# A change to a kernel

A Trainium2 kernel in Tile. Each change is traced through the code before it is run; then its result is given, and at the end why.

## The inputs

From the reference program:

~~~python
D_MODEL = 1024
BATCH = 1
SEQ = 512
DEPTH = 1
HEAD_DIM = 64
N_FOX_HEADS = 8
N_DIL_HEADS = 8
FOX_WIDTH = N_FOX_HEADS * HEAD_DIM
DIL_WIDTH = N_DIL_HEADS * HEAD_DIM
MIX_WIDTH = FOX_WIDTH + DIL_WIDTH
IN_WIDTH = 3 * FOX_WIDTH + N_FOX_HEADS + 3 * DIL_WIDTH
DILATION_PATTERNS = ((128, 1), (512, 4), (2048, 16))
Q_BLOCK = 128
RMS_EPS = 1e-6
NEG_INF = -1e30
PEER_HEADS = 8
PEER_NKEYS = 128
PEER_EXPERTS = PEER_NKEYS * PEER_NKEYS
PEER_TOPK = 16
PEER_QDIM = 256
PEER_HALF = PEER_QDIM // 2
PEER_CHUNK = 128
N_RET_HEADS = 8
RET_HEAD_DIM = D_MODEL // N_RET_HEADS
RET_WIDTH = N_RET_HEADS * RET_HEAD_DIM
RET_CHUNK = 128
ROPE_BASE = 10000.0
CONV_WIDTH = D_MODEL
CONV_GROUPS = 8
CONV_K = 3
FFN_HIDDEN = -(-8 * D_MODEL // (3 * 256)) * 256
EPS = 1e-6
N_MOD = 6
IN_SPLITS = [RET_WIDTH, RET_WIDTH, RET_WIDTH, RET_WIDTH,
             CONV_WIDTH, CONV_WIDTH, CONV_WIDTH,
             D_MODEL, D_MODEL]
IN_COLS = sum(IN_SPLITS)
_drawn_inputs = setup_inputs
def setup_inputs(seed=0):
    out = dict(first_inputs(seed))
    for name, value in second_inputs(seed + 1).items():
        if name != "x":
            out[name + "_2"] = value
    return out
def setup_inputs(seed=0):
    import zlib
    import numpy as np
    out = dict(_drawn_inputs(seed))
    spreads = {}
    factors = {'b_forget': 23.696,
     'ada_b_2': 3.128,
     'norm_mix_g_2': 8.0,
     'ret_w_out_2': 2.751,
     'norm_ffn_g_2': 64.0,
     'final_norm_g_2': 7.828}
    for name, (base, spread) in spreads.items():
        noise = np.random.default_rng([zlib.crc32(name.encode()), seed]).standard_normal(out[name].shape)
        drawn = base * np.exp(spread * noise) if base else spread * noise
        out[name] = __import__('jax').numpy.asarray(drawn.astype(out[name].dtype))
    for name, factor in factors.items():
        out[name] = (out[name] * factor).astype(out[name].dtype)
    return out
~~~

## The kernel

This version passes the check below. Parts that the changes do not touch are left out, as marked.

~~~python
from contextlib import ExitStack, contextmanager
import numpy as np
import concourse.bass as bass
import concourse.tile as tile
from concourse import mybir
from concourse._compat import with_exitstack
F32 = mybir.dt.float32
F32R = mybir.dt.float32r
BF16 = mybir.dt.bfloat16
I32 = mybir.dt.int32
U32 = mybir.dt.uint32
AF = mybir.ActivationFunctionType
OP = mybir.AluOpType
AX = mybir.AxisListType
T = 512
D = 1024
KD = 8
NTB = 4
NH = 8
HD = 64
HB = 22
NEXP = 16384
EPS = 1e-6
NEG = -1e30
LOW = -3.0e38
FP16 = mybir.dt.float16
ND = 3
GT = ND * 128
GSCALE = 2.0 ** 14
LEAD = 34
FAR = 20
NA = 5
LQ = (3,)
LU = (3,)
MT = 3
PACE = 1.0
ME = 8
MG = 1
GB = 8
VT = 3
NROW = 3
CAND = [(a, 16 // (a + 1)) for a in range(16)]
NCAND = sum(n for _, n in CAND)
def f32(ap):
    return ap.bitcast(F32)
def some(ap, s):
    return ap.rearrange("p (b t) -> p b t", t=128)[:, s]
ALL = slice(0, 4)
HALF = (slice(0, 2), slice(2, 4))
TAIL = (slice(0, 4, 3), slice(1, 3))
class Stats:
    def __init__(self, b):
        self.b = b
        self.ps = b.bank("at", "st")
        self.sum = b.tmp.tile([128, T], F32, tag="sum", bufs=1, name="sum")
        self.first = True
    def add(self, k, x, s=ALL):
        b, nc = self.b, self.b.nc
        sq = self.sum if k == 0 else b.tmp.tile([128, T], F32, tag="sq", bufs=2, name="sq")
        nc.scalar.activation(some(sq, s), some(x, s), AF.Square)
        if 0 < k < KD - 1:
            nc.vector.tensor_tensor(some(self.sum, s), some(self.sum, s), some(sq, s), OP.add)
        if k >= KD - 2:
            src = sq if k == KD - 1 else self.sum
            for tb in range(NTB)[s]:
                nc.tensor.matmul(self.ps[:, tb:tb + 1], lhsT=src[:, tb * 128:tb * 128 + 128], rhs=b.mean_w,
                                 start=self.first, stop=k == KD - 1, skip_group_check=True)
                self.first = False
    def mean(self, s=ALL):
        return self.ps[:, s]
class Builder:
    def __init__(self, ctx, tc, a, out):
        self.nc = tc.nc
        self.tc = tc
        self.a = a
        self.out = out
        ep = ctx.enter_context
        self.const = ep(tc.tile_pool(name="const", bufs=1))
        dram = ep(tc.tile_pool(name="dram", bufs=1, space=bass.MemoryType.DRAM))
        self.dr = {"negc": dram.tile([8, T], F32, name="negc_d"),
                   "gates": dram.tile([128, GT // 16, 128, 16], F32, name="gates_d"),
                   "gel": dram.tile([FAR, 128, GT], F32, name="gel_d")}
        self.big = ep(tc.tile_pool(name="big", bufs=1))
        self.w = ep(tc.tile_pool(name="w", bufs=3))
    @contextmanager
    def phase(self, name, slots, t2, banks, small=2):
        self.nt2, self.banks = t2, banks
        with ExitStack() as s:
            if slots:
                self.act = s.enter_context(self.tc.tile_pool(name="act" + name, bufs=slots, reuse_waits="tile"))
            self.tmp = s.enter_context(self.tc.tile_pool(name="tmp" + name, bufs=2, reuse_waits="tile"))
            self.small = s.enter_context(self.tc.tile_pool(name="small" + name, bufs=small, reuse_waits="tile"))
            self.psp = s.enter_context(self.tc.tile_pool(name="ps" + name, bufs=1, space=bass.MemoryType.PSUM, reuse_waits="tile"))
            yield
    def bank(self, tag, name, shape=(128, 512)):
        return self.psp.tile(list(shape), F32, tag=tag, bufs=self.banks[tag], name=name)
    def slot(self, shape, dt, name):
        return self.act.tile(shape, dt, tag="slot", name=name)
    def mm(self, name="mm"):
        return self.bank("mm", name)
    def t2(self, name, dt=F32, shape=(128, 512)):
        return self.tmp.tile(list(shape), dt, tag="t2", bufs=self.nt2, name=name)
    def wload(self, src, shape, low=None, to=None):
        nc = self.nc
        ws = self.w.tile(shape, F32, tag="ws", bufs=4, name="ws")
        nc.sync.dma_start(ws, src)
        wh, wl = to or (self.w.tile(shape, F32R, tag=n, bufs=3, name=n) for n in ("wh", "wl"))
        nc.scalar.activation(wh, ws, AF.Copy)
        (low or nc.vector).tensor_tensor(wl, ws, f32(wh), OP.subtract)
        return wh, wl
    def mm3(self, out, wh, wl, xh, xl, first, last):
        mm = self.nc.tensor.matmul
        mm(out, lhsT=wh, rhs=xh, start=first, stop=False)
        mm(out, lhsT=wh, rhs=xl, start=False, stop=False)
        mm(out, lhsT=wl, rhs=xh, start=False, stop=last)
    def proj_chunk(self, out, src, xh, xl, nk=KD, per=None, low=None):
        per = per or nk
        for k0 in range(0, nk, per):
            n = min(per, nk - k0)
            wh, wl = self.wload(src[:, k0:k0 + n, :], [128, n, 128], low)
            for k in range(n):
                self.mm3(out, wh[:, k], wl[:, k], xh[:, k0 + k], xl[:, k0 + k],
                         k0 + k == 0, k0 + k == nk - 1)
    def proj_nat(self, dst, src, xh, xl, copy, tags, tbs=range(NTB)):
        mm = self.nc.tensor.matmul
        acc = [self.bank(t, "nat") for t in tags]
        for b in range(4):
            wh, wl = self.wload(src[b], [128, 2, 512])
            for tb, o in zip(tbs, acc):
                t = slice(tb * 128, tb * 128 + 128)
                for j in range(2):
                    k = 2 * b + j
                    mm(o, lhsT=xh[:, k, t], rhs=wh[:, j], start=k == 0, stop=False)
                    mm(o, lhsT=xh[:, k, t], rhs=wl[:, j], start=False, stop=False)
                    mm(o, lhsT=xl[:, k, t], rhs=wh[:, j], start=False, stop=k == KD - 1)
            if b < 3:
                yield
        for tb, o in zip(tbs, acc):
            copy(tb, dst[:, tb], o)
        yield
    def split(self, hi, lo, src):
        self.nc.scalar.activation(hi, src, AF.Copy)
        self.nc.vector.tensor_tensor(lo, src, f32(hi), OP.subtract)
    def rsqrt(self, ms, name, eps=EPS):
        nc = self.nc
        v, w, y, t = (self.small.tile(list(ms.shape), F32, name=f"{name}{i}") for i in range(4))
        nc.vector.tensor_scalar(v, ms, float(eps), None, op0=OP.add)
        nc.vector.tensor_scalar(t.bitcast(I32), v.bitcast(I32), 1, None, op0=OP.logical_shift_right)
        nc.vector.tensor_scalar(y.bitcast(I32), t.bitcast(I32), -1.0, float(0x5F3759DF), op0=OP.mult, op1=OP.add)
        nc.vector.tensor_scalar(w, v, -0.5, None, op0=OP.mult)
        for _ in range(3):
            nc.vector.tensor_tensor(t, y, y, OP.mult)
            nc.vector.tensor_tensor(t, t, w, OP.mult)
            nc.vector.scalar_tensor_tensor(y, t, 1.5, y, op0=OP.add, op1=OP.mult)
        return y
    def spread(self, r, p=None):
        n = r.shape[1]
        if p is None:
            p = self.bank("at", "spread", (128, 4, 128))
        for i in range(n):
            self.nc.tensor.transpose(p[:, i], r[:, i:i + 1].to_broadcast([128, 128]), self.ident)
        return p[:, :n]
    def consts(self):
        nc, a, c = self.nc, self.a, self.const
        self.hT = self.big.tile([128, KD, T], F32, name="hT")
        self.xh = self.big.tile([128, KD, T], F32R, name="xh")
        self.xl = self.big.tile([128, KD, T], F32R, name="xl")
        self.xt = self.big.tile([128, D], F32, name="xt")
        self.mean_w = c.tile([128, 1], F32, name="mean_w")
        nc.vector.memset(self.mean_w, 1.0 / D)
        self.vec = c.tile([128, a["vecs"].shape[1]], F32, name="vec")
        nc.scalar.dma_start(self.vec, a["vecs"])
        self.ones1 = c.tile([128, 1], F32, name="ones1")
        nc.vector.memset(self.ones1, 1.0)
        o = self.a["vec_off"]
        self.v = {n: self.vec[:, o[n]:o[n] + w] for n, w in self.a["vec_w"].items()}
    def consts2(self):
        nc, a, c = self.nc, self.a, self.const
        self.ident = c.tile([128, 128], F32, name="ident")
        nc.sync.dma_start(self.ident, a["k_ident"])
        tri = c.tile([128, 128], F32, name="tri")
        nc.sync.dma_start(tri, a["k_tri"])
        self.bf = c.tile([8, 1], F32, name="bf")
        nc.sync.dma_start(self.bf, a["b_forget"])
        self.identb = c.tile([128, 128], BF16, name="identb")
        nc.vector.tensor_copy(self.identb, self.ident)
        self.tri = c.tile([128, 128], BF16, name="trib")
        nc.vector.tensor_copy(self.tri, tri)
    def ada(self, j):
        nc, a = self.nc, self.a
        if j == 0:
            self.cs = self.const.tile([128, KD], F32, name="cs")
            nc.scalar.activation(self.cs, self.v["c"], AF.Silu)
            self.mod = self.const.tile([128, 48], F32, name="mod")
        acc = self.tmp.tile([128, D], F32, tag="fa", bufs=2, name="ada")
        for k in range(KD):
            w = self.w.tile([128, D], F32, tag="ws", bufs=4, name="ws")
            nc.sync.dma_start(w, a["ada_w"][j, k])
            f = self.cs[:, k:k + 1]
            if k == 0:
                nc.scalar.activation(acc, w, AF.Copy, scale=f)
            elif k < NA:
                nc.vector.scalar_tensor_tensor(acc, w, f, acc, op0=OP.mult, op1=OP.add)
            else:
                nc.scalar.activation(w, w, AF.Copy, scale=f)
                nc.gpsimd.tensor_tensor(acc, acc, w, OP.add)
        p = self.bank("pt", "adaps")
        for m in range(8):
            nc.tensor.matmul(p[:, m:m + 1], lhsT=acc[:, m * 128:m * 128 + 128], rhs=self.ones1,
                             start=True, stop=True)
        nc.vector.tensor_tensor(self.mod[:, j * 8:j * 8 + 8], p[:, 0:8],
                                self.v["ada_b"][:, j * 8:j * 8 + 8], OP.add)
        if j == 5:
            self.gs = self.const.tile([128, 16], F32, name="gs")
            for i, (g, sc) in enumerate((("norm_mix_g", 1), ("norm_ffn_g", 4))):
                nc.vector.scalar_tensor_tensor(self.gs[:, i * 8:i * 8 + 8], self.mod[:, sc * 8:sc * 8 + 8], 1.0,
                                               self.v[g], op0=OP.add, op1=OP.mult)
    def norm_split(self, s, g, r, shift=None, each=None, p=None):
        nc = self.nc
        rs = self.spread(r, p)
        for k in range(KD):
            xh, xl = some(self.xh[:, k], s), some(self.xl[:, k], s)
            y = some(self.t2("y"), slice(0, r.shape[1]))
            nc.vector.scalar_tensor_tensor(y, some(self.hT[:, k], s), g[:, k:k + 1], rs, op0=OP.mult, op1=OP.mult)
# ... lines 225 to 232 left out
            if shift is None or k % 2:
                (nc.gpsimd if k % 2 else nc.vector).tensor_tensor(xl, y, f32(xh), OP.subtract)
            if each:
                each(k, y)
    def proj_halves(self, outs, srcs, mid):
        w = [self.wload(i, [128, KD, 128], self.nc.gpsimd) for i in srcs]
        for h in range(2):
            if h:
                mid()
            t = slice(256 * h, 256 * h + 256)
            for o, (wh, wl) in zip(outs, w):
                for k in range(KD):
                    self.mm3(o[:, t], wh[:, k], wl[:, k], self.xh[:, k, t], self.xl[:, k, t], k == 0, k == KD - 1)
    def attention(self):
# ... lines 247 to 252 left out
        r = self.const.tile([128, NTB], F32, name="r1")
# ... lines 254 to 257 left out
        for b in range(4):
# ... lines 259 to 263 left out
            if b == 3:
                self.consts2()
                for k in range(KD):
                    st.add(k, self.hT[:, k])
                nc.vector.tensor_copy(r, self.rsqrt(st.mean(), "n1"))
            next(half[0])
        for _ in range(2):
            next(half[1])
        self.norm_split(ALL, g, r)
        for _ in half[1]:
            pass
        mh = self.slot([128, KD, T], F32R, "mixh")
        ml = self.slot([128, KD, T], F32R, "mixl")
        qk = self.qk(0)
        p = self.mm("fg")
        self.proj_chunk(p, a["w_in_t"][16], xh, xl)
        self.forget(p)
        for c in range(8):
            ahead = self.qk(c + 1) if c < 7 else None
            self.heads(c, *qk, v, mh, ml)
            qk = ahead
            if 1 <= c <= 6:
                self.ada(c - 1)
        self.half1 = self.const.tile([128, 2], F32, name="half1")
        def after(h, st):
            r = self.rsqrt(st.mean(HALF[h]), "n2")
            if h == 0:
                self.norm_split(HALF[0], self.v["norm2_g"], r)
            else:
                nc.vector.tensor_copy(self.half1, r)
        self.resid(a["w_out"], mh, ml, ("mm", "mm"), after)
    def qk(self, c):
        nc, a, xh, xl = self.nc, self.a, self.xh, self.xl
        kind = c // 4
        ks, qh, ql = ([self.tmp.tile([128, T], F32R, tag=f"{n}{i}", name=n) for i in range(2)]
                      for n in ("ks", "qh", "ql"))
        p = self.mm("q")
        self.proj_chunk(p, a["w_in_t"][8 * kind + c % 4], xh, xl)
        for i in range(2):
            u = p[64 * i:64 * i + 64]
            nc.gpsimd.memset(f32(ql[i][64:128]), 0.0)
            nc.scalar.activation(qh[i][0:64], u, AF.Copy, scale=HD ** -0.5)
            nc.scalar.activation(qh[i][64:128], u, AF.Copy, scale=HD ** -0.5)
            nc.vector.scalar_tensor_tensor(ql[i][0:64], u, HD ** -0.5, f32(qh[i][0:64]),
                                           op0=OP.mult, op1=OP.subtract)
        p = self.mm("k")
        self.proj_chunk(p, a["w_in_t"][8 * kind + 4 + c % 4], xh, xl)
        for i in range(2):
            u = p[64 * i:64 * i + 64]
            nc.scalar.activation(ks[i][0:64], u, AF.Copy)
            nc.vector.tensor_tensor(ks[i][64:128], u, f32(ks[i][0:64]), OP.subtract)
        return ks, qh, ql
    def heads(self, c, ks, qh, ql, v, mh, ml):
        nc, a = self.nc, self.a
        fox = c < 4
        den = self.small.tile([128, NTB, 2], F32, name="den")
        o = self.bank("o", "o", (128, NTB, 2, HD))
        bias = []
        for i in range(2):
            h = 2 * (c % 4) + i
            b = self.tmp.tile([128, T], F32, tag="bias", bufs=3, name="bias")
            if fox:
                nc.sync.dma_start(b, self.dr["negc"][h].partition_broadcast(128))
            else:
                nc.sync.dma_start(b, a["k_dil"][:, h])
            bias.append(b)
        for tb in range(NTB):
            n = 128 * (tb + 1)
            w = max(n, 256)
            t = slice(tb * 128, n)
            for i in range(2):
                s = self.bank("at", "s")
                nc.tensor.matmul(s[:, :w], lhsT=qh[i][:, t], rhs=ks[i][:, :w], start=True, stop=False)
                nc.tensor.matmul(s[:, :w], lhsT=ql[i][:, t], rhs=ks[i][:, :w], start=False, stop=not fox)
                if fox:
                    nc.tensor.matmul(s[:, t], lhsT=self.identb, rhs=self.tri, start=False, stop=True)
                b = bias[i][:, :n] if fox else bias[i][:, 512 - n:]
                e = self.tmp.tile([128, T], F32, tag="e", bufs=4, name="e")
                m = self.small.tile([128, 1], F32, tag="m", bufs=4, name="m")
                nc.vector.tensor_tensor_reduce(e[:, :n], s[:, :n], b, scale=-1.0, scalar=3.0e38,
                                               op0=OP.add, op1=OP.min, accum_out=m)
                nc.scalar.activation(e[:, :n], e[:, :n], AF.Exp, bias=m, scale=-1.0, accum_out=den[:, tb, i:i + 1])
                pt = self.bank("pt", "pt", (128, 4, 128))
                for sb in range(tb + 1):
                    nc.tensor.transpose(pt[:, sb], e[:, sb * 128:sb * 128 + 128], self.ident)
                pts = self.tmp.tile([128, 4, 128], F32, tag="pts", bufs=3, name="pts")
                if i:
                    nc.vector.tensor_copy(pts[:, :tb + 1], pt[:, :tb + 1])
                else:
                    nc.scalar.activation(pts[:, :tb + 1], pt[:, :tb + 1], AF.Copy)
                for sb in range(tb + 1):
                    nc.tensor.matmul(o[:, tb, i], lhsT=pts[:, sb],
                                     rhs=v[:, sb, (2 * c + i) * HD:(2 * c + i + 1) * HD],
                                     start=sb == 0, stop=sb == tb)
        rd = self.small.tile([128, NTB, 2], F32, name="rd")
        nc.vector.reciprocal(rd, den)
        mix = self.tmp.tile([128, NTB, 2, HD], F32, tag="mix", bufs=1, name="mix")
        nc.vector.tensor_tensor(mix, o, rd[:, :, :, None].to_broadcast([128, NTB, 2, HD]), OP.mult)
        p = self.bank("pt", "mt")
        for tb in range(NTB):
            nc.tensor.transpose(p[:, tb * 128:tb * 128 + 128], mix[:, tb].rearrange("p i d -> p (i d)"), self.ident)
        self.split(mh[:, c], ml[:, c], p)
    def resid(self, w, xh, xl, tags, after, gate=None):
        nc = self.nc
        st = Stats(self)
        def add(m, p, t, s):
            h = self.hT[:, m, t]
            if gate is None:
                nc.vector.tensor_tensor(h, p[:, t], h, OP.add)
            else:
                nc.vector.scalar_tensor_tensor(h, p[:, t], gate[:, m:m + 1], h, op0=OP.mult, op1=OP.add)
            st.add(m, self.hT[:, m], s)
        n = KD - len(tags)
        for m in range(n):
            p = self.mm("res")
            self.proj_chunk(p, w[m], xh, xl)
            add(m, p, slice(0, T), ALL)
        keep = self.slot([128, KD - n, 2, KD, 128], F32R, "wlast")
        ws = [self.wload(w[m], [128, KD, 128], to=(keep[:, m - n, 0], keep[:, m - n, 1])) for m in range(n, KD)]
        ps = [self.bank(t, "res") for t in tags]
        for h in range(2):
            t = slice(256 * h, 256 * h + 256)
            for m in range(n, KD):
                p, (wh, wl) = ps[m - n], ws[m - n]
                for k in range(KD):
                    self.mm3(p[:, t], wh[:, k], wl[:, k], xh[:, k, t], xl[:, k, t], k == 0, k == KD - 1)
                add(m, p, t, HALF[h])
            after(h, st)
    def forget(self, p):
        nc = self.nc
        f1, f2 = (self.tmp.tile([8, 2, T], F32, tag="fa", bufs=2, name="fg") for _ in range(2))
        z, m, e, u = f1[:, 0], f1[:, 1], f2[:, 0], f2[:, 1]
        nc.vector.tensor_scalar(z, p[0:8], self.bf, None, op0=OP.add)
        nc.vector.scalar_tensor_tensor(m, z, -1.0, z, op0=OP.mult, op1=OP.min)
        nc.scalar.activation(e, m, AF.Exp)
        nc.vector.tensor_scalar(u, e, 1.0, None, op0=OP.add)
        nc.vector.tensor_scalar(m, u, 1.0, None, op0=OP.subtract)
        nc.vector.tensor_tensor(e, e, m, OP.subtract)
        nc.vector.reciprocal(m, u)
        nc.vector.tensor_tensor(e, e, m, OP.mult)
        nc.scalar.activation(m, u, AF.Ln)
        nc.vector.tensor_tensor(e, e, m, OP.add)
        nc.vector.scalar_tensor_tensor(e, z, 0.0, e, op0=OP.min, op1=OP.subtract)
        nc.vector.memset(z, 1.0)
        nc.vector.tensor_tensor_scan(u, z, e, 0.0, op0=OP.mult, op1=OP.add)
        nc.vector.tensor_scalar(z, u, -1.0, None, op0=OP.mult)
        nc.scalar.dma_start(self.dr["negc"], z)
    def queries(self):
        nc, a = self.nc, self.a
        xh, xl = self.xh, self.xl
        xp = {}
        def xt(k, y):
            if k % 4 == 0:
                xp[0] = self.bank("at", "xt")
            nc.tensor.transpose(xp[0][:, k % 4 * 128:k % 4 * 128 + 128], y[:, 1], self.ident)
            if k % 4 == 3:
                nc.scalar.activation(self.xt[:, k // 4 * 512:k // 4 * 512 + 512], xp[0], AF.Copy)
        self.ef = self.big2.tile([128, NTB, 8, 16], F32, name="ef")
        self.g = self.big2.tile([128, NTB, 8, 16], F32, name="g")
        pend = None
        for c in range(16):
            if c % 4 == 0:
                tv = self.small.tile([128, 4, NTB, 16], F32, name="tv")
                ti = self.small.tile([128, 4, NTB, 16], U32, name="ti")
            if c == 0:
                ps = [self.mm("q") for _ in range(3)]
                self.proj_halves(ps, [a["wq"][i] for i in range(3)],
                                 lambda: self.norm_split(HALF[1], self.v["norm2_g"], self.half1, each=xt))
            if c < 3:
                p = ps[c]
            else:
                p = self.mm("q")
                self.proj_chunk(p, a["wq"][c], xh, xl, low=nc.vector if c % 4 in LQ else nc.gpsimd)
            q = self.t2("qc")
            nc.scalar.activation(q, p, AF.Copy)
            sk = self.tmp.tile([128, 128], F32, tag="sk", bufs=3, name="sk")
            nc.sync.dma_start(sk, a["subkeys"][c])
            s = self.bank("at", "sp", (128, 4, 128))
            for tb in range(NTB):
                nc.tensor.matmul(s[:, tb], lhsT=q[:, tb * 128:tb * 128 + 128], rhs=sk,
                                 start=True, stop=True)
            sc = self.tmp.tile([128, 4, 128], F32, tag="sc", bufs=3, name="sc")
            nc.scalar.activation(sc, s, AF.Copy)
            for tb in range(NTB):
                self.top16(sc[:, tb], tv[:, c % 4, tb], ti[:, c % 4, tb])
            self.more(nc.vector if c % 4 in LU else nc.gpsimd)
            if pend is not None:
                next(pend, None)
            if c % 4 == 3:
                pend = self.level2(c // 4, tv, ti)
        for _ in pend:
            for _ in range(MT):
                self.more(nc.gpsimd)
    def level2(self, grp, tv, ti):
        nc = self.nc
        tf = self.small.tile([128, 4, NTB, 16], F32, name="tf")
        nc.scalar.activation(tf, ti, AF.Copy)
        v = tv.rearrange("p (h q) t k -> p h q t k", q=2)
        x = tf.rearrange("p (h q) t k -> p h q t k", q=2)
        x1 = self.small.tile([128, 2, NTB, 16], F32, name="x1")
        nc.scalar.activation(x1, x[:, :, 0], AF.Copy, scale=128.0)
        cand = self.small.tile([128, 2, NTB, NCAND], F32, name="cand")
        cidx = self.small.tile([128, 2, NTB, NCAND], F32, name="cidx")
        o = 0
        for i, n in CAND:
            sh = [128, 2, NTB, n]
            nc.vector.tensor_tensor(cand[:, :, :, o:o + n], v[:, :, 1, :, 0:n],
                                    v[:, :, 0, :, i:i + 1].to_broadcast(sh), OP.add)
            nc.gpsimd.tensor_tensor(cidx[:, :, :, o:o + n], x[:, :, 1, :, 0:n],
                                    x1[:, :, :, i:i + 1].to_broadcast(sh), OP.add)
            o += n
        yield
        cv = self.small.tile([128, 2, NTB, 16], F32, name="cv")
        ci = self.small.tile([128, 2, NTB, 16], U32, name="ci")
        cf = self.small.tile([128, 2, NTB, 16], FP16, name="cf")
        for h in range(2):
            for tb in range(NTB):
                self.top16(cand[:, h, tb], cv[:, h, tb], ci[:, h, tb])
            nc.scalar.activation(cf[:, h], ci[:, h], AF.Copy)
        e = self.small.tile([128, 2, NTB, 16], F32, name="ex")
        nc.vector.tensor_tensor(e, cv, cv[:, :, :, 0:1].to_broadcast([128, 2, NTB, 16]), OP.subtract)
        nc.scalar.activation(e, e, AF.Exp)
        yield
        for h in range(2):
            for tb in range(NTB):
                oh = self.tmp.tile([128, NCAND, 16], FP16, tag="oh", bufs=3, name="oh")
                nc.vector.tensor_tensor(oh, self.iotac, cf[:, h, tb, None, :].to_broadcast([128, NCAND, 16]),
                                        OP.is_equal)
                ov = self.tmp.tile([128, NCAND, 16], F32, tag="ov", bufs=2, name="ov")
                (nc.vector if grp == 3 and tb % 2 else nc.gpsimd).tensor_tensor(ov, oh, cidx[:, h, tb, :, None].to_broadcast([128, NCAND, 16]), OP.mult)
                nc.vector.tensor_reduce(self.ef[:, tb, 2 * grp + h], ov.rearrange("p c k -> p k c"),
                                        axis=AX.X, op=OP.add)
            if h == 0:
                yield
        z = self.small.tile([128, 2, NTB], F32, name="z")
        nc.vector.tensor_reduce(z, e, axis=AX.X, op=OP.add)
        nc.vector.reciprocal(z, z)
        nc.vector.tensor_tensor(self.g[:, :, 2 * grp:2 * grp + 2].rearrange("p t h k -> p h t k"), e,
                                z[:, :, :, None].to_broadcast([128, 2, NTB, 16]), OP.mult)
    def top16(self, s, v, i):
        nc = self.nc
        n = s.shape[-1]
        nc.vector.max(v[:, 0:8], s)
        nc.vector.max_index(i[:, 0:8], v[:, 0:8], s)
        r = self.small.tile([128, 128], F32, tag="rest", bufs=2, name="rest")
        nc.vector.match_replace(r[:, :n], v[:, 0:8], s, LOW)
        nc.vector.max(v[:, 8:16], r[:, :n])
        nc.vector.max_index(i[:, 8:16], v[:, 8:16], r[:, :n])
    def gates(self):
        nc = self.nc
        eu = self.small.tile([128, NTB, 128], U32, bufs=1, name="eu")
        nc.vector.tensor_copy(eu, self.ef.rearrange("p t h k -> p t (h k)"))
        self.eidx = self.big2.tile([128, 128], U32, name="eidx")
        nc.vector.tensor_copy(self.eidx, eu[:, NTB - 1])
        self.gt = self.big2.tile([128, 128], F32, name="gt")
        nc.vector.tensor_copy(self.gt, self.g[:, NTB - 1].rearrange("p h k -> p (h k)"))
        iu = self.small.tile([128, 2, ND, 128], U32, bufs=1, name="iu")
        nc.vector.tensor_scalar(iu[:, 0], eu[:, :ND], 7, None, op0=OP.logical_shift_right)
        nc.vector.tensor_scalar(iu[:, 1], eu[:, :ND], 127, None, op0=OP.bitwise_and)
        iff = self.small.tile([128, 2, ND, 128], F32, bufs=1, name="iff")
        nc.vector.tensor_copy(iff, iu)
        iT = [self.small.tile([128, GT], FP16, bufs=1, name=f"iT{j}") for j in range(2)]
        gT = [self.small.tile([128, GT], FP16, bufs=1, name=f"gT{j}") for j in range(2)]
        for j in range(3):
            p = self.bank("at", "it")
            for tb in range(ND):
                src = iff[:, j, tb] if j < 2 else self.g[:, tb].rearrange("p h k -> p (h k)")
                nc.tensor.transpose(p[:, tb * 128:tb * 128 + 128], src, self.ident)
            if j < 2:
                nc.scalar.activation(iT[j], p[:, :GT], AF.Copy)
            else:
                nc.scalar.activation(gT[0], p[:, :GT], AF.Copy, scale=GSCALE)
                nc.vector.scalar_tensor_tensor(gT[1], p[:, :GT], GSCALE, gT[0], op0=OP.mult, op1=OP.subtract)
        for c in range(GT // 16):
            gs = self.tmp.tile([128, 128, 16], F32, tag="gs", bufs=2, name="gst")
            for q in range(2):
                t0 = 16 * c + 8 * q
                o = [self.tmp.tile([128, 128, 8], FP16, tag=f"o{j}", name=f"o{j}") for j in range(4)]
                def bc(x):
                    return x[:, None, t0:t0 + 8].to_broadcast([128, 128, 8])
                nc.vector.tensor_tensor(o[0], self.iota8, bc(iT[0]), OP.is_equal)
                nc.vector.tensor_tensor(o[1], self.iota8, bc(iT[1]), OP.is_equal)
                nc.vector.tensor_tensor(o[2], o[1], bc(gT[0]), OP.mult)
                nc.gpsimd.tensor_tensor(o[3], o[1], bc(gT[1]), OP.mult)
                for w in range(2):
                    p = self.bank("g", "gp", (128, 4, 128))
                    for t in range(4):
                        i = 4 * w + t
                        nc.tensor.matmul(p[:, t], lhsT=o[0][:, :, i], rhs=o[2][:, :, i], start=True, stop=False)
                        nc.tensor.matmul(p[:, t], lhsT=o[0][:, :, i], rhs=o[3][:, :, i], start=False, stop=True)
                    nc.scalar.activation(gs[:, :, 8 * q + 4 * w:8 * q + 4 * w + 4],
                                         p.rearrange("p t i -> p i t"), AF.Copy, scale=1.0 / GSCALE)
            nc.sync.dma_start(self.gd[:, c], gs)
            if c % MG == 0:
                self.more()
    def more(self, low=None):
        i = self.un
        if i - FAR >= min(128, self.vn + LEAD):
            return
        self.un += 1
        j = i - FAR if i >= FAR else 128 - FAR + i
        h = self.gel.tile([128, GT], F32, tag="gel", bufs=LEAD, name="gel")
        if i < 128:
            self.upart(j, h, low)
        if i < FAR:
            self.nc.sync.dma_start(self.dr["gel"][i], h)
            return
        if i >= 128:
            self.nc.sync.dma_start(h, self.dr["gel"][i - 128])
        self.hid[j] = h
    def upart(self, j, h, low):
        nc = self.nc
        wh, wl = self.wload(self.a["u_blk"][j], [128, KD, 128], low)
        p = self.pu.tile([128, GT], F32, tag="u", bufs=2, name="up")
        for k in range(KD):
            self.mm3(p, wh[:, k], wl[:, k], self.xh[:, k, :GT], self.xl[:, k, :GT], k == 0, k == KD - 1)
        nc.scalar.activation(h, p, AF.Gelu)
    def vprep(self, j, low):
        nc = self.nc
        if j % GB == 0:
            self.gr = self.tmp.tile([128, GT // 16, GB, 16], F32, tag="gr", bufs=2, name="gr")
            nc.sync.dma_start(self.gr, self.gd[:, :, j:j + GB, :])
        w = self.hid.pop(j)
        wv = w.rearrange("p (c t) -> p c t", t=16)
        nc.vector.tensor_tensor(wv, wv, self.gr[:, :, j % GB], OP.mult)
        ah = self.tmp.tile([128, GT], F32R, tag="ah", bufs=VT, name="ah")
        al = self.tmp.tile([128, GT], F32R, tag="al", bufs=VT, name="al")
        self.split(ah, al, w)
        vh, vl = self.wload(self.a["v_blk"][j], [128, D], low)
        return j, ah, al, vh, vl
    def vmul(self, tb, q, j, ah, al, vh, vl):
        mm = self.nc.tensor.matmul
        t = slice(tb * 128, tb * 128 + 128)
        d = slice(q * 512, q * 512 + 512)
        o = self.oacc[2 * tb + q]
        mm(o, lhsT=ah[:, t], rhs=vh[:, d], start=j == 0, stop=False)
        mm(o, lhsT=ah[:, t], rhs=vl[:, d], start=False, stop=False)
        mm(o, lhsT=al[:, t], rhs=vh[:, d], start=False, stop=j == 127)
    def row(self, table, j):
        u = self.tmp.tile([128, D], F32, tag="row", bufs=NROW, name="row")
        self.nc.gpsimd.indirect_dma_start(out=u, out_offset=None, in_=self.a[table],
                                          in_offset=bass.IndirectOffsetOnAxis(ap=self.eidx[:, j:j + 1], axis=0))
        return u
    def gather_step(self, i):
        nc = self.nc
        if i == 0:
            self.hg = self.small.tile([128, 128], F32, bufs=1, name="hg")
            self.wg = self.small.tile([128, 128], F32, bufs=1, name="wg")
            self.acc = self.tmp.tile([128, D], F32, tag="acc", bufs=1, name="acc")
        if i < 128:
            u = self.row("peer_u", i)
            scr = self.tmp.tile([128, D], BF16, tag="scr", bufs=1, name="scr")
            nc.vector.tensor_tensor_reduce(scr, u, self.xt, scale=1.0, scalar=0.0,
                                           op0=OP.mult, op1=OP.add, accum_out=self.hg[:, i:i + 1])
            return
        j = i - 128
        if j == 0:
            nc.scalar.activation(self.wg, self.hg, AF.Gelu)
            nc.vector.tensor_tensor(self.wg, self.wg, self.gt, OP.mult)
        u = self.row("peer_v", j)
        if j == 0:
            nc.vector.tensor_scalar(self.acc, u, self.wg[:, 0:1], None, op0=OP.mult)
        else:
            nc.vector.scalar_tensor_tensor(self.acc, u, self.wg[:, j:j + 1], self.acc, op0=OP.mult, op1=OP.add)
    def back(self, tb, q, src):
        nc = self.nc
        p = self.pu.tile([128, 4, 128], F32, tag="u", bufs=2, name="bk")
        for j in range(4):
            nc.tensor.transpose(p[:, j], src[:, j * 128:j * 128 + 128], self.ident)
        h = self.hT[:, 4 * q:4 * q + 4, tb * 128:tb * 128 + 128]
        nc.vector.tensor_tensor(h, p, h, OP.add)
        sq = self.tmp.tile([128, 4, 128], F32, tag="row", bufs=NROW, name="sqt")
        nc.scalar.activation(sq, h, AF.Square)
        for j in range(4):
            k = 4 * q + j
            nc.tensor.matmul(self.st4[:, tb], lhsT=sq[:, j], rhs=self.gw[:, k], start=k == 0, stop=k == 7)
    def between(self, s, p):
        nc = self.nc
        v = self.small.tile([128, 2, 2], F32, name="v4")
        nc.vector.tensor_scalar(v[:, 0], self.st4[:, s, 0], EPS, None, op0=OP.add)
        nc.vector.scalar_tensor_tensor(v[:, 1], v[:, 0], EPS, self.st4[:, s, 1], op0=OP.mult, op1=OP.add)
        r = self.rsqrt(v, "n3", 0.0)
        nc.vector.tensor_copy(self.r1[:, s], r[:, 0])
        if p is None:
            nc.vector.tensor_copy(self.half1, r[:, 1])
        else:
            self.norm_split(s, self.gg, r[:, 1], self.mod[:, 0:8], p=p)
    def peer(self):
        nc, tc = self.nc, self.tc
        self.hid = {}
        self.un = self.vn = 0
        with ExitStack() as s:
            self.gd = self.dr["gates"]
            self.big2 = s.enter_context(tc.tile_pool(name="big2", bufs=1, reuse_waits="tile"))
            self.gel = s.enter_context(tc.tile_pool(name="gel", bufs=1, reuse_waits="tile"))
            self.pu = s.enter_context(tc.tile_pool(name="pu", bufs=1, space=bass.MemoryType.PSUM, reuse_waits="tile"))
            with self.phase("q", 0, 4, {"mm": 3, "at": 3}):
                self.iotac = self.small.tile([128, NCAND, 16], FP16, bufs=1, name="iotac")
                nc.gpsimd.iota(self.iotac, pattern=[[1, NCAND], [0, 16]], base=0, channel_multiplier=0,
                               allow_small_or_imprecise_dtypes=True)
                self.queries()
            with self.phase("g", 0, 1, {"at": 2, "g": 4}):
                self.iota8 = self.small.tile([128, 128, 8], FP16, bufs=1, name="iota8")
                nc.gpsimd.iota(self.iota8, pattern=[[1, 128], [0, 8]], base=0, channel_multiplier=0,
                               allow_small_or_imprecise_dtypes=True)
                self.gates()
            with self.phase("e", 0, 2, {"acc": 6}):
                self.oacc = [self.bank("acc", f"oacc{i}") for i in range(6)]
                last = []
                for _ in range(ME):
                    self.more(nc.gpsimd)
                done, spent, total = 0, 0, 256 - self.un
                with tc.manual_schedule(engines={mybir.EngineType.Pool}):
                    for j in range(128):
                        ahead = min(128, self.un)
                        self.more(nc.gpsimd)
                        ahead = min(128, self.un) - ahead
                        x = self.vprep(j, None if ahead else nc.gpsimd)
                        if j < 128 - VT:
                            for i in range(6):
                                self.vmul(i // 2, i % 2, *x)
                        else:
                            last.append(x)
                        self.vn = j + 1
                        spent += 1 + ahead
                        while done < (256 if j == 127 else min(256, 256 * PACE * spent / total)):
                            self.gather_step(done)
                            done += 1
                self.gw = self.small.tile([128, KD, 2], F32, bufs=1, name="gw")
# ... lines 693 to 696 left out
                self.gg = self.const.tile([128, KD], F32, name="gg")
                nc.vector.tensor_tensor(self.gg, gf, self.gs[:, 0:8], OP.mult)
                self.r1 = self.const.tile([128, NTB], F32, name="rn")
                for tb in range(ND):
                    for q in range(2):
                        for x in last:
                            self.vmul(tb, q, *x)
                        o = self.tmp.tile([128, 512], F32, tag="row", bufs=NROW, name="oev")
# ... lines 705 to 729 left out
        for dst, turn, add in ((self.sin, 0.0, 0.0), (self.cos, 0.25, np.pi / 2)):
# ... lines 731 to 789 left out
        def after(h, st):
            r = self.rsqrt(st.mean(HALF[h]), "n4")
            if h == 0:
                self.norm_split(HALF[0], self.gs[:, 8:16], r, self.mod[:, 24:32])
            else:
                nc.vector.tensor_copy(self.half1, r)
# ... lines 796 to 821 left out
        def add(m, p, t, s):
            h = self.hT[:, m, t]
            nc.vector.scalar_tensor_tensor(h, p[:, t], self.mod[:, 40 + m:41 + m], h, op0=OP.mult, op1=OP.add)
            st.add(m, self.hT[:, m], s)
# ... lines 826 to 851 left out
    def ret_head(self, h, xh, xl, v, zh, zl):
        nc, a = self.nc, self.a
        qk = []
        for sec in range(2):
# ... lines 856 to 860 left out
            q = self.tmp.tile([128, T], F32, tag="rq", bufs=3, name="rq")
# ... lines 862 to 865 left out
        dec = self.tmp.tile([128, T], F32, tag="dec", name="dec")
        nc.sync.dma_start(dec, a["k_decay"][h])
        sc = self.tmp.tile([128, 1280], F32, tag="rsc", bufs=1, name="rsc")
# ... lines 869 to 880 left out
        st = self.small.tile([128, 4, 6], F32, name="st")
        mv = self.small.tile([128, 4, 2], F32, name="mv")
# ... lines 883 to 899 left out
    def conv_chunk(self, m, xh, xl, ch, cl):
# ... lines 901 to 907 left out
        u = self.tmp.tile([128, T + 2], F32, tag="u", name="uu")
# ... lines 909 to 921 left out
def body(ctx, tc, a, out):
    b = Builder(ctx, tc, a, out)
    b.consts()
    with b.phase("a", 3, 2, {"at": 2, "mm": 2, "o": 2, "pt": 2}):
        b.attention()
    b.peer()
    with b.phase("s", 5, 3, {"at": 2, "pt": 1, "o": 1, "mm": 4}):
        b.mixer()
    with b.phase("f", 6, 5, {"at": 2, "mm": 4}):
        b.ffn()
def cols(w):
    k, n = w.shape
    return np.ascontiguousarray(w.reshape(k // 128, 128, n // 128, 128).transpose(2, 1, 0, 3))
def rows(w):
    n = w.shape[1]
    return np.ascontiguousarray(w.reshape(4, 2, 128, n // 512, 512).transpose(3, 0, 2, 1, 4))
def part(v):
    return np.ascontiguousarray(v.reshape(-1, 128).T)
def layout(x):
# ... lines 941 to 944 left out
    t = [w[:, 0:1024], w[:, 1544:2568], w[:, 1536:1664]]
    f["w_in_t"] = cols(np.concatenate(t, axis=1))
    f["w_in_v"] = rows(np.concatenate([w[:, 1024:1536], w[:, 2568:3080]], axis=1))
    f["b_forget"] = np.ascontiguousarray(i["b_forget"].reshape(8, 1))
    f["w_out"] = cols(i["w_out"][0])
# ... lines 950 to 967 left out
    vec = {"norm1_g": part(i["norm1_g"]), "norm2_g": part(i["norm2_g"]), "normf_g": part(i["normf_g"]),
# ... lines 969 to 971 left out
           "inv_freq": np.concatenate([inv, inv]).astype(np.float32).reshape(128, 1)}
    f["vecs"] = np.ascontiguousarray(np.concatenate(list(vec.values()), axis=1))
    p = np.arange(128)
    f["k_ident"] = np.eye(128, dtype=np.float32)
    f["k_tri"] = np.where(p[None, :] <= p[:, None], 0.0, NEG).astype(np.float32)
    d = p[:, None] - np.arange(T)[None, :] + 384
    mult = ((d >= 0) & (d <= 128)).astype(np.int64) + ((d >= 0) & (d % 4 == 0)) + ((d >= 0) & (d % 16 == 0))
# ... lines 979 to 992 left out
def kernel(**inputs):
# ... lines 994 to 999 left out
    for n, v in arrays.items():
        feed[f"in_{n}"] = v
        a[n] = nc.dram_tensor(f"in_{n}", v.shape, mybir.dt.from_np(v.dtype), kind="ExternalInput").ap()
    out = nc.dram_tensor("out_0", (128, KD, T), F32, kind="ExternalOutput").ap()
# ... lines 1004 to 1009 left out
~~~

## The check

Each version is built for the chip and then run in the instruction-level simulator with its race detector on. The run must end, and the outputs must be finite and agree with the reference within bounds. A version can fail by a data race, a semaphore race, a deadlock, NaN or inf, wrong values, a read of memory that it has not written, or a refusal by the build. The simulator fills memory that was never written with NaN and refuses most reads of bytes that still belong to an earlier tile. Tile gives a tile its slot at its first write; tiles of one tag take their slots in the order in which the code first writes them, while other ready work may be reordered; a deadlock over slots is found when the kernel is built.

## Change 1, to the kernel above

~~~diff
--- before.py
+++ after.py
@@ -30,8 +30,8 @@
 LEAD = 34
 FAR = 20
 NA = 5
-LQ = (3,)
-LU = (3,)
+LQ = ()
+LU = (2,3)
 MT = 3
 PACE = 1.0
 ME = 8
@@ -451,6 +451,15 @@
                 next(pend, None)
             if c % 4 == 3:
                 pend = self.level2(c // 4, tv, ti)
+        for _ in range(2):
+            next(pend)
+            for _ in range(MT):
+                self.more(nc.gpsimd)
+        nc.scalar.activation(self.g, self.g, AF.Exp)
+        z = self.small.tile([128, NTB, 8], F32, name="z")
+        nc.vector.tensor_reduce(z, self.g, axis=AX.X, op=OP.add)
+        nc.vector.reciprocal(z, z)
+        nc.vector.tensor_tensor(self.g, self.g, z[:, :, :, None].to_broadcast([128, NTB, 8, 16]), OP.mult)
         for _ in pend:
             for _ in range(MT):
                 self.more(nc.gpsimd)
@@ -480,9 +489,8 @@
             for tb in range(NTB):
                 self.top16(cand[:, h, tb], cv[:, h, tb], ci[:, h, tb])
             nc.scalar.activation(cf[:, h], ci[:, h], AF.Copy)
-        e = self.small.tile([128, 2, NTB, 16], F32, name="ex")
+        e = self.g[:, :, 2 * grp:2 * grp + 2].rearrange("p t h k -> p h t k")
         nc.vector.tensor_tensor(e, cv, cv[:, :, :, 0:1].to_broadcast([128, 2, NTB, 16]), OP.subtract)
-        nc.scalar.activation(e, e, AF.Exp)
         yield
         for h in range(2):
             for tb in range(NTB):
@@ -495,11 +503,6 @@
                                         axis=AX.X, op=OP.add)
             if h == 0:
                 yield
-        z = self.small.tile([128, 2, NTB], F32, name="z")
-        nc.vector.tensor_reduce(z, e, axis=AX.X, op=OP.add)
-        nc.vector.reciprocal(z, z)
-        nc.vector.tensor_tensor(self.g[:, :, 2 * grp:2 * grp + 2].rearrange("p t h k -> p h t k"), e,
-                                z[:, :, :, None].to_broadcast([128, 2, NTB, 16]), OP.mult)
     def top16(self, s, v, i):
         nc = self.nc
         n = s.shape[-1]
~~~

### Trace

**Step 1. The hunks in order.**
- Hunk 1: `LQ = ()` and `LU = (2,3)`. `LQ` picks the engine of the `wl` subtract for the `wq` chunks. `LU` picks it for the `u_blk` chunks in `more`. Tags `ws`, `wh` and `wl` are concerned.
- Hunk 2: in `queries`, after the loop over c, two `next(pend)` calls with `MT` `more` calls each. Then come one in-place Exp over `self.g` [128, 4, 8, 16], a `small` tile `z` [128, 4, 8], a reduce, a reciprocal and an in-place multiply. The old drain loop follows.
- Hunk 3: in `level2`, `e` becomes a view of `self.g`, heads 2·grp and 2·grp+1. The tile `ex` and the Exp per group go.
- Hunk 4: the `z` tile, the reduce, the reciprocal and the final multiply per group go from the tail of `level2`.

**Step 2. Hunk 1, `LQ`.** `low=nc.vector if c % 4 in LQ else nc.gpsimd` now always gives gpsimd. For c = 3, 7, 11, 15 the instruction is `(low or nc.vector).tensor_tensor(wl, ws, f32(wh), OP.subtract)`. Is it legal on Pool? `ws`, `wh` and `wl` come from `self.w`, an SBUF pool, so no PSUM operand reaches GpSimd, which the Trainium skill says cannot touch PSUM. Chunks 4, 5 and 6 already took this path with the same shapes [128, 8, 128]. The operands meet the engine's limits.

**Step 3. Hunk 1, `LU`.** `self.more(nc.vector if c % 4 in LU else nc.gpsimd)` now gives vector also for c = 2, 6, 10, 14. The value goes through `upart` to `wload`, with the same subtract in SBUF on VectorE. For `LU = (3,)` this form ran on vector at c = 3. The order of first writes of `ws` (DMA), `wh` (ACT) and `wl` follows the calls: `proj_chunk` for c, then `more` for c. Neither call moves. Could the move from Pool to DVE close a cycle over the 3 slots of `wl`? The wl of `more` at c = 2 waits for its ws and wh, and for the matmuls on the wl three allocations back. In code order those matmuls come earlier: the first three `wl` are from `proj_halves`, and all their matmuls are written inside that call. Taken in code order, every release precedes the reuse, so no wait points forward. A three-operand subtract with two SBUF inputs starting at partition 0 is not the case of differing quadrants.

**Step 4. The generator, by hand.** `level2` yields three times: after `cand`/`cidx`, after `e`, and after h = 0 of the one-hot part.
- c = 3: `pend` is None, so it is skipped; `pend = level2(0)`.
- c = 4: first yield. c = 5: second, `e` of group 0 written. c = 6: third. c = 7: `next(pend, None)` ends the generator, then `pend = level2(1)`.
- c = 12, 13, 14: the three yields of group 2. c = 15: it ends, then `pend = level2(3)`.

After the loop, could `next(pend)` without a default raise StopIteration? It is called twice on a generator with three yields, so it stops at the second yield and cannot raise. The second call has run the `e` subtract of group 3.

The drain loop `for _ in pend` then gets the third yield, runs its 3 `more` calls, and resumes to the end, which writes h = 1 of group 3 into `ef`. Before, the drain gave 3 yields × 3 = 9 `more` calls. Now it is 2 × 3 + 3 = 9. With 16 from the loop, `self.un` is 25 both times, and the limit test `i - FAR >= min(128, self.vn + LEAD)` has i − 20 at most 4 against 34. The `gel` order and the spill for i < 20 are unchanged.

**Step 5. Is every byte of `self.g` written before the Exp?** `e = self.g[:, :, 2 * grp:2 * grp + 2]` covers heads 0–1, 2–3, 4–5, 6–7 for grp 0 to 3, all 4 token blocks and all 16 k. Groups 0, 1 and 2 wrote it at c = 5, 9, 13, and group 3 in the second `next`. The Exp is written after all four, and no group writes `self.g` after it, since the last part of `level2` now only fills `oh`, `ov` and `ef`. A late raw difference would overwrite a probability; for group 3 the order closes this, because the subtract stands before the second `yield`.

**Step 6. Operands of the subtract.** The output is the view "p t h k -> p h t k" of shape [128, 2, 4, 16], which matches `cv` and the broadcast `cv[:, :, :, 0:1]`. The removed last multiply wrote exactly this view on the same engine with three free dimensions, so the form has a precedent; the view is fp32 in SBUF with its partitions in dim 0.

**Step 7. The new softmax.** `nc.scalar.activation(self.g, self.g, AF.Exp)` is fp32, same address, same elements, in place; it reads values at most 0. `tensor_reduce` over X takes [128, 4, 8, 16] to `z` [128, 4, 8], the shapes agreeing. `reciprocal(z, z)` acts on sums of at least 1, as the maximum contributes exp(0). The multiply takes `z[:, :, :, None]` broadcast to [128, 4, 8, 16], again the exact shape of `self.g`. Is the value the same as before? Per token, head and k it is exp(v − max) over its sum across k = 16; the layout index of head is 2·grp + h in both. The result is the same softmax.

**Step 8. Order between DVE and ACT on `self.g`.** The subtracts (DVE), Exp (ACT), reduce and multiply (DVE) all touch one tracked tile. The removed Exp and multiply took their cross-engine order from dependencies on `ex`; the new ones take theirs from overlap on `self.g`. The DVE chain reduce → reciprocal → multiply is a same-engine read after write, which the Trainium skill says needs a semaphore; Tile emits it from tile accesses. No manual schedule surrounds `queries`, as `manual_schedule` is opened only in phase "e".

**Step 9. Lifetimes of other tiles.** `ex` had 2 slots of 512 bytes; they go. `z` grows from 32 to 128 bytes per partition per slot, and is allocated once. Space in phase "q" therefore falls. `cv`, `ci`, `cf`, `cidx` and `cand` keep their allocation points. `cf` and `cidx` of group 3 are still read after the softmax block, and nothing in that block allocates their tags. `cv` is no longer needed beyond the subtract, as before.

**Step 10. Readers of `self.g`.** `gates` reads `self.g[:, NTB - 1]` and `self.g[:, tb]` after `queries` returns, so after the multiply in program order. `big2` outlives phase "q". `ef` for group 3, h = 1, is finished by the drain loop before the return.

**Step 11. Weighing.** No fault was met. The riskiest new access is the whole-tile in-place Exp over `self.g`, which needs group 3's differences; it is closed by the second `next(pend)`, which runs the subtract before the second `yield`. The engine moves of hunk 1 keep tag order and SBUF operands. The omitted lines are not in the changed path. The forecast is that the version builds, ends and agrees with the reference.

Verdict before the run: it passes the check (chance of passing: 91 in 100).

### Result

The version passed the check.

## Why change 1 passed

A near version read memory that it had not written, or went out of bounds:

~~~text
RuntimeError: Attempt to read data for sbuf tensor g_2954 (id: 508) accessed memory that's potentially conflicting with
  - mixh_467 (line 98, id: 66)
~~~

From that version to this one:

~~~diff
--- before.py
+++ after.py
@@ -31,5 +31,5 @@
 FAR = 20
 NA = 5
-LQ = (3,)
+LQ = ()
 LU = (2,3)
 MT = 3
@@ -452,5 +452,8 @@
             if c % 4 == 3:
                 pend = self.level2(c // 4, tv, ti)
-        next(pend)
+        for _ in range(2):
+            next(pend)
+            for _ in range(MT):
+                self.more(nc.gpsimd)
         nc.scalar.activation(self.g, self.g, AF.Exp)
         z = self.small.tile([128, NTB, 8], F32, name="z")
@@ -458,6 +461,4 @@
         nc.vector.reciprocal(z, z)
         nc.vector.tensor_tensor(self.g, self.g, z[:, :, :, None].to_broadcast([128, NTB, 8, 16]), OP.mult)
-        for _ in range(MT):
-            self.more(nc.gpsimd)
         for _ in pend:
             for _ in range(MT):
~~~

The merged softmax works in place on all of `self.g`, so all 8 heads must hold differences before `nc.scalar.activation(self.g, self.g, AF.Exp)` is issued. In `level2` those differences come from the `e` subtract, which stands between the first and second `yield`. Groups 0, 1 and 2 reach it in the loop at c = 5, 9 and 13. Group 3's generator is only created at c = 15, so it has run nothing when the loop ends.

The line that keeps this right is `for _ in range(2):` with `next(pend)`. The first call builds `cand` and `cidx`; the second runs the subtract for heads 6 and 7.

The near version had a single `next(pend)` before the Exp. Heads 6 and 7 of `g` were then unwritten, and their bytes still belonged to `mixh`, the attention phase's slot tile. The message names that pair, `g_2954` against `mixh_467`. The reading instruction is not named; likely it is the Exp.

The rule comes from the check and the message: most reads of bytes that still belong to an earlier tile are refused, and this one was. Tile orders conflicting accesses as the code issues them, so it cannot supply a write that is issued later. By the code, the near version's group 3 subtract would also have landed after the multiply, leaving raw differences as gates (not run).

On a chip. No chip run of this version is shown, and a pass in the simulator leaves that open.

The trace in hindsight. The forecast was right. Steps 4 and 5 decided it: three yields in `level2`, two calls after the loop, and the `e` subtract of group 3 standing before the second `yield`. The recount agrees: writes at c = 5, 9 and 13; 9 `more` calls after the loop both before and after; `self.un` 25 after 16 in the loop; `ex` 512 bytes per slot; `z` from 32 to 128 bytes. The result settles for the simulator the open points on the engine moves, slot order and space. Step 11 sets the left-out lines aside; the printed `queries`, `level2` and `gates` carry the argument without them.

To carry over. When work per group inside a generator is merged into one instruction over the whole tile, count the `next` calls the last group has received at that point and check that its write stands before the yield reached.
